# A change to a kernel

A Trainium2 kernel in raw Bass for eight cores. Each change is traced through the code before it is run; then its result is given, and at the end why.

## The inputs

From the reference program:

~~~python
D_MODEL = 1024
BATCH = 8
SEQ = 2048
DEPTH = 2
PLE_DIM = 256
HEAD_DIM = 64
DA_HEADS = 4
DA_V = 2 * HEAD_DIM
DA_QK = DA_HEADS * 2 * HEAD_DIM
DA_WIDTH = DA_HEADS * DA_V
MLA_HEADS = 8
MLA_NOPE = 64
MLA_ROPE = 32
MLA_V = 64
MLA_Q_RANK = 256
MLA_KV_RANK = 128
MLA_WIDTH = MLA_HEADS * MLA_V
SW_HEADS = 8
SW_KV_HEADS = 2
SW_GROUP = SW_HEADS // SW_KV_HEADS
SW_WINDOW = 128
SW_WIDTH = SW_HEADS * HEAD_DIM
N_BRANCHES = 3
REL_BUCKETS = 32
REL_MAX_DIST = 128
BIAS_HEADS = DA_HEADS + SW_HEADS
Q_BLOCK = 128
ROPE_THETA = 10000.0
EPS = 1e-6
NEG = -1e30
IN_SIZES = (DA_QK, DA_QK, DA_WIDTH, DA_WIDTH,
            MLA_Q_RANK, MLA_KV_RANK, MLA_ROPE, MLA_WIDTH,
            SW_HEADS * HEAD_DIM, SW_KV_HEADS * HEAD_DIM, SW_KV_HEADS * HEAD_DIM, SW_WIDTH,
            N_BRANCHES * D_MODEL)
IN_TOTAL = sum(IN_SIZES)
def setup_inputs(seed: int = 0) -> dict:
    key = jax.random.key(seed)
    ks = jax.random.split(key, 24)
    f32 = jnp.float32
    def nrm(k, shape, scale):
        return jax.random.normal(k, shape, f32) * scale
    def gain(k, shape):
        return 1.0 + 0.05 * jax.random.normal(k, shape, f32)
    start = jax.random.randint(ks[2], (BATCH, 1), 0, 4096, dtype=jnp.int32)
    positions = start + jnp.arange(SEQ, dtype=jnp.int32)[None, :]
    return {
        "x": nrm(ks[0], (BATCH, SEQ, D_MODEL), 1.0),
        "p": nrm(ks[1], (DEPTH, BATCH, SEQ, PLE_DIM), 1.0),
        "positions": positions,
        "rel_bias": nrm(ks[3], (REL_BUCKETS, BIAS_HEADS), 0.3),
        "norm_pre": gain(ks[4], (DEPTH, D_MODEL)),
        "norm_post": gain(ks[5], (DEPTH, D_MODEL)),
        "w_in": nrm(ks[6], (DEPTH, D_MODEL, IN_TOTAL), D_MODEL ** -0.5),
        "da_lambda": nrm(ks[7], (DEPTH, 4, HEAD_DIM), 0.1),
        "da_subln": gain(ks[8], (DEPTH, DA_V)),
        "mla_q_norm": gain(ks[9], (DEPTH, MLA_Q_RANK)),
        "mla_w_qb": nrm(ks[10], (DEPTH, MLA_Q_RANK, MLA_HEADS * (MLA_NOPE + MLA_ROPE)), MLA_Q_RANK ** -0.5),
        "mla_kv_norm": gain(ks[11], (DEPTH, MLA_KV_RANK)),
        "mla_w_kvb": nrm(ks[12], (DEPTH, MLA_KV_RANK, MLA_HEADS * (MLA_NOPE + MLA_V)), MLA_KV_RANK ** -0.5),
        "sw_sinks": nrm(ks[13], (DEPTH, SW_HEADS), 0.5),
        "w_br_a": nrm(ks[14], (DEPTH, DA_WIDTH, D_MODEL), DA_WIDTH ** -0.5),
        "w_br_b": nrm(ks[15], (DEPTH, MLA_WIDTH, D_MODEL), MLA_WIDTH ** -0.5),
        "w_br_c": nrm(ks[16], (DEPTH, SW_WIDTH, D_MODEL), SW_WIDTH ** -0.5),
        "w_out": nrm(ks[17], (DEPTH, D_MODEL, D_MODEL), D_MODEL ** -0.5),
        "w_ple_gate": nrm(ks[18], (DEPTH, D_MODEL, D_MODEL), D_MODEL ** -0.5),
        "w_ple_proj": nrm(ks[19], (DEPTH, PLE_DIM, D_MODEL), PLE_DIM ** -0.5),
    }
~~~

## The kernel

This version passes the check below. Parts that the changes do not touch are left out, as marked.

~~~python
import math
import numpy as np
import ml_dtypes
import concourse.bass as bass
import concourse.mybir as mybir
from concourse.ap import AP
from concourse.bass_utils import run_bass_kernel_spmd
F32 = mybir.dt.float32
BF16 = mybir.dt.bfloat16
I32 = mybir.dt.int32
U8 = mybir.dt.uint8
AF = mybir.ActivationFunctionType
ALU = mybir.AluOpType
S_ = 2048
D_ = 1024
NT = 16
NL = 2
EPS = 1e-6
NEG = -30000.0
IN_TOTAL = 7328
OFF = dict(a_q=0, a_k=512, a_v=1024, a_z=1536, b_lat=2048, b_z=2464,
           c_q=2976, c_k=3488, c_v=3616, c_z=3744, g=4256)
class Sem:
    def __init__(self, nc, name, seen):
        self.h = nc.alloc_semaphore(name)
        self.n = 0
        self.table = {}
        self.seen = seen.get(name, {})
        self.name = name
    def mark(self, *key, by=1):
        self.n += by
        self.table[key] = self.n
        return by
    def at(self, *key):
        return self.seen.get(key, 1)
def emit(seen):
    nc = bass.Bass("TRN2", target_bir_lowering=False)
    def DI(name, shape, dt):
        return nc.dram_tensor(name, list(shape), dt, kind="ExternalInput")
# ... lines 40 to 61 left out
    out_d = nc.dram_tensor("out", [S_, D_], F32, kind="ExternalOutput")
    scr_d = nc.dram_tensor("scr", [12, 383], F32, kind="Internal")
    ARENA = 212736
    arena = nc.alloc_sbuf_tensor("arena", [128, ARENA], U8)
    top = [0]
    peak = [0]
    def alloc(shape, dt, el):
        n = int(np.prod(shape))
        off = top[0]
        top[0] += (n * el + 63) // 64 * 64
        peak[0] = max(peak[0], top[0])
        assert top[0] <= ARENA, ("SBUF overflow", top[0])
        return view(off, shape, dt, el)
    def view(off, shape, dt, el):
        n = int(np.prod(shape))
        a = arena[:, off:off + n * el].bitcast(dt)
        if len(shape) == 2:
            a = a.rearrange("p (a b) -> p a b", b=shape[1])
        elif len(shape) == 3:
            a = a.rearrange("p (a b c) -> p a b c", b=shape[1], c=shape[2])
        return a
    def f32(*shape): return alloc(shape, F32, 4)
    def b16(*shape): return alloc(shape, BF16, 2)
    def i32(*shape): return alloc(shape, I32, 4)
    ps_t = nc.alloc_psum_tensor("ps", [128, 8, 512], F32)
    def PS(b, n=512): return ps_t[:, b, 0:n]
    def PSB(b): return ps_t[:, b, :].bitcast(BF16)
    def bcast_row(handle, off, n):
        return AP(handle, off, [[0, 128], [1, n]])
    sems = []
    def sem(name):
        s = Sem(nc, name, seen)
        sems.append(s)
        return s
# ... lines 96 to 102 left out
    s_row = sem("dma_rows")
# ... lines 104 to 121 left out
    s_th = sem("tanh_done")
    s_sz = sem("silu_done")
    s_u = sem("u_step")
    s_ut = sem("u_transposed")
    s_uc = sem("u_copied")
    s_kr = sem("krope_copied")
    s_rp = sem("rope_step")
    s_g = sem("gate_matmul")
    s_tg = sem("gate_tanh")
    s_ac = sem("merge_step")
    s_yo = sem("out_matmul")
    s_ysq = sem("out_square")
    s_t1 = sem("post_normed")
    s_xr = sem("x_plus")
    s_xb = sem("x_bf16")
    s_xt = sem("x_transposed")
    s_xc = sem("x_transpose_copied")
    s_pg = sem("ple_matmul")
    s_pt = sem("ple_tanh")
    s_pf = sem("ple_done")
    s_out = sem("dma_out")
    xres = f32(NT, D_)
    hT = b16(8, S_)
    UT_BASE = top[0]
    uT = b16(12, S_)
    ident = b16(128)
    cosT = f32(NT, 16)
    sinT = f32(NT, 16)
    cbias = f32(12)
    maskT = f32(128)
    Jsb = f32(128)
    stat = f32(128)
    stati = i32(16)
# ... lines 155 to 159 left out
    junk = b16(D_)
# ... lines 161 to 193 left out
    WQ = b16(8, 4, 128); WKV = b16(8, 256); WZc = b16(8, 128)
    ckT = b16(S_); cv = b16(NT, 2, 65); qT_c = b16(S_); up_c = b16(NT, 128)
    OcpC = [f32(4, 65), f32(4, 65)]
    sk = f32(8)
    szp_c = uT[:, 11, :].rearrange("p (a b) -> p a b", b=128)
    fTb = [hn[0].bitcast(F32), hn[1].bitcast(F32)]
    top[0] = m_s0
    y2 = b16(7, S_)
    m_m2 = top[0]
    WG = [b16(8, 3, 128), b16(8, 3, 128)]
    WB = [b16(4, 3, 128), b16(4, 3, 128)]
    acc = f32(512)
    Tsb = [hn[0].bitcast(F32), hn[1].bitcast(F32)]
    tmpm = junk.bitcast(F32)
    top[0] = m_m2
    Tg = f32(D_); t1 = f32(D_); x1b = b16(D_); x1T = b16(8, 128)
    wout = view(UT_BASE, (8, D_), BF16, 2)
    wpg = view(UT_BASE + 16384, (8, D_), BF16, 2)
    wpp = view(UT_BASE + 32768, (2, D_), BF16, 2)
    pTl = view(UT_BASE + 36864, (2, S_), BF16, 2)
    gpost = view(UT_BASE + 45056, (D_,), F32, 4)
    V2 = ps_t[:, 0:2, :].rearrange("p a b -> p (a b)")
    G2 = ps_t[:, 2:4, :].rearrange("p a b -> p (a b)")
    P2 = ps_t[:, 4:6, :].rearrange("p a b -> p (a b)")
    def lam_init(l): return 0.8 - 0.6 * math.exp(-0.3 * l)
    def geom(qb, j, band, span):
        i_lo = max(j, 4 * qb)
        i_hi = 4 * qb + 3 if band is None else min(4 * qb + 3, j + band)
        off = (i_lo - 4 * qb) * 128
        d_hi = min(i_hi, j + span - 1)
        nd = max(0, d_hi - i_lo + 1)
        return i_lo, i_hi, off, (i_hi - i_lo + 1) * 128, nd
    def blocks(qb, band):
        return list(range(0 if band is None else max(0, 4 * qb - band), 4 * qb + 4))
    def steps(stage):
        out = []
        band, span = {"a": (None, 2), "b": (None, 1), "c": (1, 2)}[stage]
        for hd in range(4 if stage == "a" else 8):
            for qb in range(4):
                for m in range(2 if stage == "a" else 1):
                    for j in blocks(qb, band):
                        out.append((hd, qb, m, j))
        return out
    STEP = {}
# ... lines 238 to 243 left out
    TPREV = {}
    used = [None, None]
    tk_ = 0
    TBUF = {}
# ... lines 248 to 255 left out
    BAR = {}
    def stage_end(h, e, *dma):
        BAR[e] = BAR.get(e, 0) + 1
        for s in dma:
            h.wait_ge(s.h, s.n)
        h.drain().then_inc(s_bar.h, 1)
        h.wait_ge(s_bar.h, 5 * BAR[e])
    def pe_attn(pe, l, st, hd, qb, m, qT, kT, p0, Kd, v, dv1, ocol, extra):
        band, span = {"a": (None, 2), "b": (None, 1), "c": (1, 2)}[st]
        js = blocks(qb, band)
        def scores(j):
            n = STEP[(l, st, hd, qb, m, j)]
            i_lo, i_hi, off, ncols, nd = geom(qb, j, band, span)
            if n >= 2:
                pe.wait_ge(s_P.h, s_P.at(n - 2))
            pe.matmul(PS(4 + n % 2)[:, off:off + ncols], kT[p0:p0 + Kd, j * 128:(j + 1) * 128],
                      qT[p0:p0 + Kd, qb * 512 + off:qb * 512 + off + ncols], start=True, stop=True
                      ).then_inc(s_S.h, s_S.mark(n))
# ... lines 274 to 277 left out
        for idx, j in enumerate(js):
# ... lines 279 to 283 left out
            for i in range(i_lo, i_hi + 1):
                mm = pe.matmul(PS(i % 4)[:, ocol:ocol + dv1], PTs[n % 2][:, (i - 4 * qb) * 128:(i - 4 * qb + 1) * 128],
                               v[:, j, :], start=False, stop=False, skip_group_check=True)
                if i == i_hi:
                    mm.then_inc(s_V.h, s_V.mark(n))
    def pe_program(pe):
        free = {}
        def bank(b):
            if b in free:
                s, k = free[b]
                pe.wait_ge(s.h, s.at(*k))
        def fm(l, nm, h_, w, M, src, nkc, evac):
            for tb in range(4):
                b = 6 + tb % 2
                bank(b)
                for kc in range(nkc):
                    lw = w[:, kc, :] if nkc > 1 else w
                    rhs = src[:, kc, tb * 512:(tb + 1) * 512] if nkc > 1 else src[:, tb * 512:(tb + 1) * 512]
                    mm = pe.matmul(PS(b)[0:M, :], lw, rhs, start=kc == 0, stop=kc == nkc - 1)
                mm.then_inc(s_pj.h, s_pj.mark(l, nm, h_, tb))
                free[b] = (evac, (l, nm, h_, tb))
        def tm(l, nm, h_, w, evac):
            for tg in range(4):
                b = 6 + tg % 2
                bank(b)
                for t4 in range(4):
                    t = tg * 4 + t4
                    for kc in range(8):
                        mm = pe.matmul(PS(b)[:, t4 * 128:(t4 + 1) * 128], hT[:, kc, t * 128:(t + 1) * 128], w[:, kc, :],
                                       start=kc == 0, stop=kc == 7)
                mm.then_inc(s_pj.h, s_pj.mark(l, nm, h_, tg))
                free[b] = (evac, (l, nm, h_, tg))
        def utr(l, st, hd, up):
            for t in range(NT):
                b = 6 + t % 2
                bank(b)
                if t == 0:
                    pe.wait_ge(s_u.h, s_u.at(l, st, hd, 15))
                pe.transpose(PSB(b)[:, 512:640], up[:, t, :], ident).then_inc(s_ut.h, s_ut.mark(l, st, hd, t))
                free[b] = (s_uc, (l, st, hd, t))
# ... lines 324 to 329 left out
        for l in range(NL):
# ... lines 331 to 348 left out
            def projA(hh):
                W = WAs[hh % 2]
                pe.wait_ge(s_w[hh % 2].h, s_w[hh % 2].at(l, "a", hh))
                fm(l, "aq", hh, W[:, :, 0, :], 128, hT, 8, s_ev)
                fm(l, "ak", hh, W[:, :, 1, :], 128, hT, 8, s_ea)
                tm(l, "av", hh, W[:, :, 2, :], s_ev)
            projA(0)
            for hd in range(4):
# ... lines 357 to 362 left out
                W = WAs[hd % 2]
# ... lines 364 to 379 left out
            for ps_ in range(2):
                for t in range(NT):
# ... lines 382 to 389 left out
                    for kc in range(8):
                        mm = pe.matmul(PS(b)[:, 0:416], hT[:, kc, t * 128:(t + 1) * 128], Wlat[:, kc, :], start=kc == 0, stop=kc == 7)
                    mm.then_inc(s_pj.h, s_pj.mark(l, "lat%d" % ps_, t))
                    if ps_ == 1:
                        b4 = 4 + t % 2
# ... lines 395 to 397 left out
                        for c in range(3):
                            pe.transpose(PSB(b4)[:, c * 128:(c + 1) * 128], hn[t % 2][:, c * 128:(c + 1) * 128], ident)
                        pe.transpose(PSB(b4)[0:96, 384:512], krt[:, 0:96], ident).then_inc(s_tr.h, s_tr.mark(l, "lat", t))
            stage_end(pe, "pe")
            free.clear()
            pe.wait_ge(s_w[1].h, s_w[1].at(l, "qb"))
            pe.wait_ge(s_w[2].h, s_w[2].at(l, "kvb"))
            for hd in range(8):
# ... lines 406 to 408 left out
                for tb in range(4):
                    b = 6 + tb % 2
                    bank(b)
                    for t4 in range(4):
                        t = tb * 4 + t4
                        for kc in range(2):
                            mm = pe.matmul(PS(b)[:, t4 * 96:(t4 + 1) * 96], qlatT[:, kc, t * 128:(t + 1) * 128],
                                           wqb[:, kc, hd * 96:(hd + 1) * 96], start=kc == 0, stop=kc == 1)
                    mm.then_inc(s_pj.h, s_pj.mark(l, "bq", hd, tb))
                    free[b] = (s_rp, (l, "q", hd, tb))
                    b4 = 4 + tb % 2
# ... lines 420 to 424 left out
                    for t4 in range(4):
                        mm = pe.transpose(PSB(b4)[0:96, t4 * 128:(t4 + 1) * 128], q_tm[:, t4, :], ident)
                    mm.then_inc(s_tr.h, s_tr.mark(l, "bq", hd, tb))
                fm(l, "bk", hd, wkvb[:, hd * 128:hd * 128 + 64], 64, kvlatT, 1, s_ea)
                for tg in range(2):
                    b = 6 + tg % 2
                    bank(b)
                    for t8 in range(8):
                        t = tg * 8 + t8
                        mm = pe.matmul(PS(b)[:, t8 * 64:(t8 + 1) * 64], kvlatT[:, t * 128:(t + 1) * 128],
                                       wkvb[:, hd * 128 + 64:hd * 128 + 128], start=True, stop=True)
                    mm.then_inc(s_pj.h, s_pj.mark(l, "bv", hd, tg))
                    free[b] = (s_ev, (l, "bv", hd, tg))
                for qb in range(4):
# ... lines 439 to 462 left out
            for c in range(8):
                wb = c % 2
                for tb in range(4):
                    for br in range(3):
                        pg = 2 * (n % 4)
                        if tb == 0 and br == 0:
                            pe.wait_ge(s_w[wb].h, s_w[wb].at(l, "m1", c))
                        if n >= 4:
                            pe.wait_ge(s_ac.h, s_ac.at(l, "prod", n - 4))
                        for kc in range(8):
                            pe.matmul(PS(pg), WG[wb][:, kc, br, :], hT[:, kc, tb * 512:(tb + 1) * 512], start=kc == 0, stop=kc == 7)
                        for kc in range(4):
                            mm = pe.matmul(PS(pg + 1), WB[wb][:, kc, br, :], uT[:, br * 4 + kc, tb * 512:(tb + 1) * 512],
                                           start=kc == 0, stop=kc == 3)
                        mm.then_inc(s_g.h, s_g.mark(l, n))
                        n += 1
            stage_end(pe, "pe")
            for i in range(3):
                pe.wait_ge(s_w[i].h, s_w[i].at(l, "m2", i))
            pe.wait_ge(s_w[3].h, s_w[3].at(l, "m2", 3))
            for t in range(NT):
                if t > 0:
                    pe.wait_ge(s_t1.h, s_t1.at(l, t - 1))
                for half in range(2):
                    for kc in range(8):
                        lhs = y2[:, kc, t * 128:(t + 1) * 128] if kc < 7 else hT[:, 0, t * 128:(t + 1) * 128]
                        mm = pe.matmul(PS(half), lhs, wout[:, kc, half * 512:(half + 1) * 512], start=kc == 0, stop=kc == 7)
                mm.then_inc(s_yo.h, s_yo.mark(l, t))
                pe.wait_ge(s_xb.h, s_xb.at(l, t))
                if t > 0:
                    pe.wait_ge(s_xc.h, s_xc.at(l, t - 1))
                for kc in range(8):
                    mm = pe.transpose(PSB(6)[:, kc * 128:(kc + 1) * 128], x1b[:, kc * 128:(kc + 1) * 128], ident)
                mm.then_inc(s_xt.h, s_xt.mark(l, t))
                pe.wait_ge(s_xc.h, s_xc.at(l, t))
                if t > 0:
                    pe.wait_ge(s_pf.h, s_pf.at(l, t - 1, "t1"))
                for half in range(2):
                    for kc in range(8):
                        pe.matmul(PS(2 + half), x1T[:, kc, :], wpg[:, kc, half * 512:(half + 1) * 512], start=kc == 0, stop=kc == 7)
                    for kc in range(2):
                        mm = pe.matmul(PS(4 + half), pTl[:, kc, t * 128:(t + 1) * 128], wpp[:, kc, half * 512:(half + 1) * 512],
                                       start=kc == 0, stop=kc == 1)
                mm.then_inc(s_pg.h, s_pg.mark(l, t))
            stage_end(pe, "pe")
    def act_attn(act, l, st, hd, qb, m, scale, cb):
        band, span = {"a": (None, 2), "b": (None, 1), "c": (1, 2)}[st]
        for j in blocks(qb, band):
            n = STEP[(l, st, hd, qb, m, j)]
            i_lo, i_hi, off, ncols, nd = geom(qb, j, band, span)
            pt = PTs[n % 2]
            if n >= 2:
                act.wait_ge(s_V.h, s_V.at(n - 2))
            if nd:
                act.wait_ge(s_T.h, s_T.at(n))
                ins = act.activation(out=pt[:, off:off + nd * 128], in_=tmpS[TBUF[n]][:, 0:nd * 128], func=AF.Exp)
            if ncols > nd * 128:
                o2 = off + nd * 128
                act.wait_ge(s_S.h, s_S.at(n))
                ins = act.activation(out=pt[:, o2:off + ncols], in_=PS(4 + n % 2)[:, o2:off + ncols], func=AF.Exp,
                                     scale=scale, bias=(cb if cb is not None else 0.0))
            ins.then_inc(s_P.h, s_P.mark(n))
    def act_program(act):
        def sz_tanh(l, nm, hd):
            for tg in range(4):
                act.wait_ge(s_pj.h, s_pj.at(l, nm, hd, tg))
                if tg >= 2:
                    act.wait_ge(s_sz.h, s_sz.at(l, nm, hd, tg - 2))
                act.activation(out=fTb[tg % 2], in_=PS(6 + tg % 2), func=AF.Tanh, scale=0.5
                               ).then_inc(s_th.h, s_th.mark(l, nm, hd, tg))
        def utr_copy(l, st, hd, kc):
            for t in range(NT):
                act.wait_ge(s_ut.h, s_ut.at(l, st, hd, t))
                act.activation(out=uT[:, kc, t * 128:(t + 1) * 128], in_=PSB(6 + t % 2)[:, 512:640], func=AF.Copy
                               ).then_inc(s_uc.h, s_uc.mark(l, st, hd, t))
        act.wait_ge(s_setv.h, s_setv.at("red"))
        act.activation(out=w1, in_=w2, func=AF.Sin, scale=0.5).then_inc(s_seta.h, s_seta.mark("s1"))
        act.wait_ge(s_setv.h, s_setv.at("abs"))
        act.activation(out=ang, in_=ang, func=AF.Sin, scale=-0.5, bias=halfpi[:, 0:1]).then_inc(s_seta.h, s_seta.mark("s2"))
        stage_end(act, "act")
        for l in range(NL):
# ... lines 544 to 550 left out
            for t in range(1, NT, 2):
                act.wait_ge(s_tr.h, s_tr.at(l, t))
                act.activation(out=hT[:, :, t * 128:(t + 1) * 128], in_=PSB(7).rearrange("p (a b) -> p a b", b=128),
                               func=AF.Copy).then_inc(s_hca.h, s_hca.mark(l, t))
            stage_end(act, "act")
            stage_end(act, "act")
            act.wait_ge(s_rp.h, s_rp.at(l, "lam0"))
            act.activation(out=stat[:, 38:40], in_=stat[:, 36:38], func=AF.Exp).then_inc(s_seta.h, s_seta.mark(l, "lam"))
            def kcopy(hh):
                for tb in range(4):
                    act.wait_ge(s_pj.h, s_pj.at(l, "ak", hh, tb))
                    act.activation(out=kT_a[:, tb * 512:(tb + 1) * 512], in_=PS(6 + tb % 2), func=AF.Copy
                                   ).then_inc(s_ea.h, s_ea.mark(l, "ak", hh, tb))
# ... lines 564 to 608 left out
            stage_end(act, "act")
            act.wait_ge(s_row.h, s_row.at(l, "sk"))
            act.activation(out=sk, in_=sk, func=AF.Exp).then_inc(s_seta.h, s_seta.mark(l, "sk"))
            for hd in range(8):
                if hd % 2 == 0:
                    sz_tanh(l, "cz", hd)
                for qb in range(4):
                    act_attn(act, l, "c", hd, qb, 0, 0.125, None)
                if hd % 2 == 1:
                    utr_copy(l, "c", hd, 8 + hd // 2)
            stage_end(act, "act")
            for n in range(96):
                act.wait_ge(s_g.h, s_g.at(l, n))
                if n >= 2:
                    act.wait_ge(s_ac.h, s_ac.at(l, "prod", n - 2))
                act.activation(out=Tsb[n % 2], in_=PS(2 * (n % 4)), func=AF.Tanh, scale=0.5).then_inc(s_tg.h, s_tg.mark(l, n))
            stage_end(act, "act")
            for t in range(NT):
                act.wait_ge(s_yo.h, s_yo.at(l, t))
                act.activation(out=junk, in_=V2, func=AF.Square, accum_out=stat[:, 0:1]).then_inc(s_ysq.h, s_ysq.mark(l, t))
                act.wait_ge(s_xr.h, s_xr.at(l, t))
                if t > 0:
                    act.wait_ge(s_xt.h, s_xt.at(l, t - 1))
                act.activation(out=x1b, in_=xres[:, t, :], func=AF.Copy).then_inc(s_xb.h, s_xb.mark(l, t))
                act.wait_ge(s_pg.h, s_pg.at(l, t))
                if t > 0:
                    act.wait_ge(s_pf.h, s_pf.at(l, t - 1, "t1"))
                act.activation(out=Tg, in_=G2, func=AF.Tanh, scale=0.5).then_inc(s_pt.h, s_pt.mark(l, t))
            stage_end(act, "act")
    def newton(dve, dst, src, n, scale, eps, sf):
        v = sf[:, 0:n]; c = sf[:, n:2 * n]; ti = stati[:, 0:n]
        dve.tensor_scalar(out=v, in0=src, scalar1=scale, scalar2=eps, op0=ALU.mult, op1=ALU.add).then_inc(s_nw.h, s_nw.mark())
        dve.wait_ge(s_nw.h, s_nw.n)
        dve.tensor_scalar(out=ti, in0=v.bitcast(I32), scalar1=1, scalar2=None, op0=ALU.logical_shift_right).then_inc(s_nw.h, s_nw.mark())
        dve.wait_ge(s_nw.h, s_nw.n)
        dve.tensor_scalar(out=ti, in0=ti, scalar1=-1.0, scalar2=float(0x5f3759df), op0=ALU.mult, op1=ALU.add).then_inc(s_nw.h, s_nw.mark())
        dve.wait_ge(s_nw.h, s_nw.n)
        dve.tensor_copy(out=dst, in_=ti.bitcast(F32)).then_inc(s_nw.h, s_nw.mark())
        for _ in range(3):
            dve.wait_ge(s_nw.h, s_nw.n)
            dve.tensor_tensor(out=c, in0=v, in1=dst, op=ALU.mult).then_inc(s_nw.h, s_nw.mark())
            dve.wait_ge(s_nw.h, s_nw.n)
            dve.tensor_tensor(out=c, in0=c, in1=dst, op=ALU.mult).then_inc(s_nw.h, s_nw.mark())
            dve.wait_ge(s_nw.h, s_nw.n)
            dve.tensor_scalar(out=c, in0=c, scalar1=-0.5, scalar2=1.5, op0=ALU.mult, op1=ALU.add).then_inc(s_nw.h, s_nw.mark())
            dve.wait_ge(s_nw.h, s_nw.n)
            dve.tensor_tensor(out=dst, in0=dst, in1=c, op=ALU.mult).then_inc(s_nw.h, s_nw.mark())
        dve.wait_ge(s_nw.h, s_nw.n)
    def dve_attn(dve, l, st, hd, qb, m, scale, bias):
        band, span = {"a": (None, 2), "b": (None, 1), "c": (1, 2)}[st]
        for j in blocks(qb, band):
            n = STEP[(l, st, hd, qb, m, j)]
            i_lo, i_hi, off, ncols, nd = geom(qb, j, band, span)
            if nd:
# ... lines 663 to 666 left out
                dve.scalar_tensor_tensor(out=tmpS[TBUF[n]][:, 0:nd * 128], in0=PS(4 + n % 2)[:, off:off + nd * 128], scalar=scale,
                                         in1=bias[:, c0:c0 + nd * 128], op0=ALU.mult, op1=ALU.add).then_inc(s_T.h, s_T.mark(n))
        return n
    def dve_program(dve):
        def own(key, ins, s=s_rp):
            return ins.then_inc(s.h, s.mark(*key))
        def copies(l, nm, h_, dst, M0, M1):
            for tb in range(4):
                dve.wait_ge(s_pj.h, s_pj.at(l, nm, h_, tb))
                dve.tensor_copy(out=dst[M0:M1, tb * 512:(tb + 1) * 512], in_=PS(6 + tb % 2)[M0:M1, :]
                                ).then_inc(s_ev.h, s_ev.mark(l, nm, h_, tb))
        def sz_mul(l, nm, hd, szp):
            for tg in range(4):
                dve.wait_ge(s_th.h, s_th.at(l, nm, hd, tg))
                dve.scalar_tensor_tensor(out=szp[:, tg * 4:(tg + 1) * 4, :].rearrange("p a b -> p (a b)"), in0=fTb[tg % 2], scalar=1.0,
                                         in1=PS(6 + tg % 2), op0=ALU.add, op1=ALU.mult).then_inc(s_sz.h, s_sz.mark(l, nm, hd, tg))
        def bc_out(l, st, hd, qb, n, Ocp, szp, up, sink):
            oc = Ocp[qb % 2]
# ... lines 685 to 687 left out
            dve.wait_ge(s_u.h, s_u.n)
            dve.tensor_copy(out=oc, in_=ps_t[:, 0:4, 0:65]).then_inc(s_O.h, s_O.mark(l, st, hd, qb))
            dve.wait_ge(s_O.h, s_O.n)
            if qb < 3:
                dve.memset(ps_t[:, 0:4, 0:65], 0.0).then_inc(s_Oz.h, s_Oz.mark(l, st, hd, qb + 1))
            if sink is not None:
                dve.tensor_scalar(out=rr[:, 0:4], in0=oc[:, :, 64], scalar1=sink, scalar2=None, op0=ALU.add
# ... lines 695 to 714 left out
        MAGIC = 12582912.0
        C1 = 6.28125
        C2 = 2.0 * math.pi - 6.28125
        dve.wait_ge(s_setv.h, s_setv.n)
        dve.tensor_scalar(out=w1, in0=ang, scalar1=1.0 / (2.0 * math.pi), scalar2=MAGIC, op0=ALU.mult, op1=ALU.add).then_inc(s_setv.h, s_setv.mark("r0"))
        dve.wait_ge(s_setv.h, s_setv.n)
        dve.tensor_scalar(out=w1, in0=w1, scalar1=-MAGIC, scalar2=None, op0=ALU.add).then_inc(s_setv.h, s_setv.mark("r1"))
        dve.wait_ge(s_setv.h, s_setv.n)
        dve.scalar_tensor_tensor(out=w2, in0=w1, scalar=-C1, in1=ang, op0=ALU.mult, op1=ALU.add).then_inc(s_setv.h, s_setv.mark("r2"))
        dve.wait_ge(s_setv.h, s_setv.n)
        dve.scalar_tensor_tensor(out=w2, in0=w1, scalar=-C2, in1=w2, op0=ALU.mult, op1=ALU.add).then_inc(s_setv.h, s_setv.mark("red"))
        dve.wait_ge(s_setv.h, s_setv.n)
        dve.tensor_scalar(out=ang, in0=w2, scalar1=-1.0, scalar2=None, op0=ALU.mult).then_inc(s_setv.h, s_setv.mark("neg"))
        dve.wait_ge(s_setv.h, s_setv.n)
        dve.tensor_tensor(out=ang, in0=ang, in1=w2, op=ALU.max).then_inc(s_setv.h, s_setv.mark("abs"))
# ... lines 730 to 739 left out
        for l in range(NL):
# ... lines 741 to 772 left out
            def qv(hh):
                copies(l, "aq", hh, qT_a, 0, 128)
                for tg in range(4):
                    dve.wait_ge(s_pj.h, s_pj.at(l, "av", hh, tg))
                    dve.tensor_copy(out=v_a[:, tg * 4:(tg + 1) * 4, 0:128], in_=PS(6 + tg % 2).rearrange("p (a b) -> p a b", b=128)
                                    ).then_inc(s_ev.h, s_ev.mark(l, "av", hh, tg))
            qv(0)
            for hd in range(4):
                dve.memset(ps_t[:, 0:4, 0:258], 0.0).then_inc(s_Oz.h, s_Oz.mark(l, "a", hd, 0))
                for qb in range(4):
# ... lines 783 to 792 left out
                    for i4 in range(4):
                        dve.wait_ge(s_nw.h, s_nw.n)
                        t = qb * 4 + i4
                        O = oc[:, i4, :]
# ... lines 797 to 834 left out
            dve.memset(vm_b[:, :, 64:65], 2.0)
            dve.wait_ge(s_sq.h, s_sq.at(l, "lat", NT - 1))
            newton(dve, stat[:, 16:32], stat[:, 0:16], 16, 1.0 / 256.0, EPS, stat[:, 64:96])
            newton(dve, rkv, stat[:, 42:58], 16, 1.0 / 128.0, EPS, rkvs)
            dve.wait_ge(s_row.h, s_row.at(l, "gkv"))
            for t in range(NT):
                p6 = PS(6 + t % 2)
# ... lines 842 to 856 left out
                dve.tensor_tensor(out=krt[:, 64:80], in0=a_, in1=b_, op=ALU.subtract)
                dve.tensor_tensor(out=krt[:, 80:96], in0=c_, in1=d_, op=ALU.add).then_inc(s_rp.h, s_rp.mark(l, "k", t, "out"))
            stage_end(dve, "dve")
            for hd in range(8):
# ... lines 861 to 881 left out
                for tg in range(2):
                    dve.wait_ge(s_pj.h, s_pj.at(l, "bv", hd, tg))
                    dve.tensor_copy(out=vm_b[:, tg * 8:(tg + 1) * 8, 0:64], in_=PS(6 + tg % 2).rearrange("p (a b) -> p a b", b=64)
                                    ).then_inc(s_ev.h, s_ev.mark(l, "bv", hd, tg))
                dve.memset(ps_t[:, 0:4, 0:65], 0.0).then_inc(s_Oz.h, s_Oz.mark(l, "b", hd, 0))
                for qb in range(4):
                    n = dve_attn(dve, l, "b", hd, qb, 0, 96.0 ** -0.5, maskT)
# ... lines 889 to 891 left out
            dve.wait_ge(s_seta.h, s_seta.at(l, "sk"))
            dve.tensor_scalar(out=sk, in0=sk, scalar1=2.0, scalar2=None, op0=ALU.mult).then_inc(s_rp.h, s_rp.mark(l, "sk"))
            dve.wait_ge(s_rp.h, s_rp.n)
            copies(l, "ck", 0, ckT, 0, 128)
# ... lines 896 to 899 left out
            for hd in range(8):
# ... lines 901 to 903 left out
                copies(l, "cq", hd, qT_c, kvh * 64, kvh * 64 + 64)
                dve.memset(ps_t[:, 0:4, 0:65], 0.0).then_inc(s_Oz.h, s_Oz.mark(l, "c", hd, 0))
                for qb in range(4):
                    n = dve_attn(dve, l, "c", hd, qb, 0, 0.125, biasT[:, 4 + hd, :])
# ... lines 908 to 910 left out
            for c in range(8):
                for tb in range(4):
                    for br in range(3):
                        pb = PS(2 * (n % 4) + 1)
                        dve.wait_ge(s_tg.h, s_tg.at(l, n))
                        dve.wait_ge(s_ac.h, s_ac.n)
                        dve.scalar_tensor_tensor(out=(acc if br == 0 else tmpm), in0=Tsb[n % 2], scalar=1.0, in1=pb, op0=ALU.add, op1=ALU.mult
                                                 ).then_inc(s_ac.h, s_ac.mark(l, "prod", n))
                        if br > 0:
                            dve.wait_ge(s_ac.h, s_ac.n)
                        if br == 1:
                            dve.tensor_tensor(out=acc, in0=acc, in1=tmpm, op=ALU.add).then_inc(s_ac.h, s_ac.mark(l, "acc", n))
                        if br == 2:
                            dst = y2[:, c, tb * 512:(tb + 1) * 512] if c < 7 else hT[:, 0, tb * 512:(tb + 1) * 512]
                            dve.tensor_tensor(out=dst, in0=acc, in1=tmpm, op=ALU.add).then_inc(s_ac.h, s_ac.mark(l, "acc", n))
                        n += 1
            stage_end(dve, "dve")
            dve.wait_ge(s_row.h, s_row.at(l, "gpost"))
            for t in range(NT):
                dve.wait_ge(s_ysq.h, s_ysq.at(l, t))
                newton(dve, stat[:, 16:17], stat[:, 0:1], 1, 1.0 / D_, 4.0 * EPS, stat[:, 64:66])
                if t > 0:
                    dve.wait_ge(s_pf.h, s_pf.at(l, t - 1, "x"))
                dve.scalar_tensor_tensor(out=t1, in0=V2, scalar=stat[:, 16:17], in1=gpost, op0=ALU.mult, op1=ALU.mult
                                         ).then_inc(s_t1.h, s_t1.mark(l, t))
                dve.wait_ge(s_xt.h, s_xt.at(l, t))
                dve.tensor_copy(out=x1T, in_=PSB(6).rearrange("p (a b) -> p a b", b=128)).then_inc(s_xc.h, s_xc.mark(l, t))
                dve.wait_ge(s_pt.h, s_pt.at(l, t))
                dve.scalar_tensor_tensor(out=t1, in0=Tg, scalar=1.0, in1=P2, op0=ALU.add, op1=ALU.mult).then_inc(s_pf.h, s_pf.mark(l, t, "t1"))
                dve.wait_ge(s_pf.h, s_pf.n)
                dve.scalar_tensor_tensor(out=xres[:, t, :], in0=t1, scalar=0.5, in1=xres[:, t, :], op0=ALU.mult, op1=ALU.add
                                         ).then_inc(s_pf.h, s_pf.mark(l, t, "x"))
            stage_end(dve, "dve")
    def pool_program(pool):
        def w_in(dst, l, c0, ncols):
            return pool.dma_start(out=dst, in_=AP(win_d, l * D_ * IN_TOTAL + c0, [[IN_TOTAL, 128], [128 * IN_TOTAL, 8], [1, ncols]]))
        def rows(dst, handle, base, stride, nkc, c0, ncols):
            return pool.dma_start(out=dst, in_=AP(handle, base + c0, [[stride, 128], [128 * stride, nkc], [1, ncols]]))
        stage_end(pool, "pool")
        for l in range(NL):
            stage_end(pool, "pool")
            stage_end(pool, "pool")
            def load_WA(hh):
                for wi, key in enumerate(("a_q", "a_k", "a_v", "a_z")):
                    w_in(WAs[hh % 2][:, :, wi, :], l, OFF[key] + hh * 128, 128
                         ).then_inc(s_w[hh % 2].h, s_w[hh % 2].mark(l, "a", hh, by=16))
            load_WA(0)
            for hd in range(4):
                if hd + 1 < 4:
                    if hd >= 1:
                        pool.wait_ge(s_ut.h, s_ut.at(l, "a", hd - 1, 3))
                    load_WA(hd + 1)
            stage_end(pool, "pool", s_w[0], s_w[1])
            w_in(Wlat, l, OFF["b_lat"], 416).then_inc(s_w[0].h, s_w[0].mark(l, "lat", by=16))
            rows(wqb, wqb_d, l * 256 * 768, 768, 2, 0, 768).then_inc(s_w[1].h, s_w[1].mark(l, "qb", by=16))
            pool.dma_start(out=wkvb, in_=AP(wkvb_d, l * 128 * 1024, [[1024, 128], [1, 1024]])).then_inc(s_w[2].h, s_w[2].mark(l, "kvb", by=16))
            stage_end(pool, "pool", s_w[0], s_w[1], s_w[2])
            for hd in range(8):
                if hd % 2 == 0:
                    if hd > 0:
                        pool.wait_ge(s_pj.h, s_pj.at(l, "bz", hd - 2, 3))
                    w_in(WZb, l, OFF["b_z"] + hd * 64, 128).then_inc(s_w[3].h, s_w[3].mark(l, "bz", hd, by=16))
                if hd > 0:
                    pool.wait_ge(s_V.h, s_V.at(STEP[(l, "b", hd - 1, 3, 0, 15)]))
                pool.tensor_copy(out=kT_b[64:96, :], in_=kropeT[64:96, :]).then_inc(s_kr.h, s_kr.mark(l, hd))
            stage_end(pool, "pool", s_w[3])
            for kvh in range(2):
                for g in range(4):
                    w_in(WQ[:, :, g, kvh * 64:(kvh + 1) * 64], l, OFF["c_q"] + kvh * 256 + g * 64, 64
                         ).then_inc(s_w[1].h, s_w[1].mark(l, "cq", by=16))
            w_in(WKV, l, OFF["c_k"], 256).then_inc(s_w[0].h, s_w[0].mark(l, "ckv", by=16))
            for hd in range(0, 8, 2):
                if hd > 0:
                    pool.wait_ge(s_pj.h, s_pj.at(l, "cz", hd - 2, 3))
                w_in(WZc, l, OFF["c_z"] + hd * 64, 128).then_inc(s_w[2].h, s_w[2].mark(l, "cz", hd, by=16))
            stage_end(pool, "pool", s_w[0], s_w[1], s_w[2])
            for c in range(8):
                wb = c % 2
                if c >= 2:
                    pool.wait_ge(s_g.h, s_g.at(l, 12 * (c - 2) + 11))
                for br in range(3):
                    w_in(WG[wb][:, :, br, :], l, OFF["g"] + br * 1024 + c * 128, 128).then_inc(s_w[wb].h, s_w[wb].mark(l, "m1", c, by=16))
                    rows(WB[wb][:, :, br, :], wbr_d[br], l * 512 * D_, D_, 4, c * 128, 128
                         ).then_inc(s_w[wb].h, s_w[wb].mark(l, "m1", c, by=16))
            stage_end(pool, "pool", s_w[0], s_w[1])
            for half in range(2):
                rows(wout[:, :, half * 512:(half + 1) * 512], wout_d, l * D_ * D_, D_, 8, half * 512, 512
                     ).then_inc(s_w[0].h, s_w[0].mark(l, "m2", 0, by=16))
            for half in range(2):
                rows(wpg[:, :, half * 512:(half + 1) * 512], wpg_d, l * D_ * D_, D_, 8, half * 512, 512
                     ).then_inc(s_w[1].h, s_w[1].mark(l, "m2", 1, by=16))
            for half in range(2):
                rows(wpp[:, :, half * 512:(half + 1) * 512], wpp_d, l * 256 * D_, D_, 2, half * 512, 512
                     ).then_inc(s_w[2].h, s_w[2].mark(l, "m2", 2, by=16))
            for half in range(2):
                pool.dma_start(out=pTl[:, :, half * 1024:(half + 1) * 1024],
                               in_=AP(pT_d, l * 256 * S_ + half * 1024, [[S_, 128], [128 * S_, 2], [1, 1024]])
                               ).then_inc(s_w[3].h, s_w[3].mark(l, "m2", 3, by=16))
            for t in range(NT):
                pool.wait_ge(s_t1.h, s_t1.at(l, t))
                pool.tensor_tensor(out=xres[:, t, :], in0=xres[:, t, :], in1=t1, op=ALU.add).then_inc(s_xr.h, s_xr.mark(l, t))
            stage_end(pool, "pool", s_w[0], s_w[1], s_w[2], s_w[3])
    def sp_program(sp):
        def const(out, in_):
            sp.dma_start(out=out, in_=in_).then_inc(s_const.h, s_const.mark("all", by=16))
        const(ident, ident_d.ap())
        const(cbias, bcast_row(relb_d, 31 * 12, 12))
        const(tab33[0:32, :], relb_d.ap())
        const(ohsb[0:33, :, :], oh_d.ap().rearrange("t b r -> b t r"))
        const(Jsb, J_d.ap())
        const(posi, pos_d.ap())
        const(invf, invf_d.ap())
        for t in range(NT):
            sp.dma_start(out=xres[:, t, :], in_=x_d.ap()[t * 128:(t + 1) * 128, :]).then_inc(s_x.h, s_x.mark("all", by=16))
        sp.wait_ge(s_setv.h, s_setv.at("tv"))
        sp.dma_start(out=scr_d.ap(), in_=tvec[0:12, :]).then_inc(s_scr.h, s_scr.mark("t", by=16))
        stage_end(sp, "sp", s_scr)
        def row(l, key, out, in_):
            sp.dma_start(out=out, in_=in_).then_inc(s_row.h, s_row.mark(l, key, by=16))
        for l in range(NL):
            row(l, "gpre", gpre, bcast_row(npre_d, l * D_, D_))
            stage_end(sp, "sp", s_row)
            row(l, "thk", Thk, AP(scr_d, 0, [[1, 128], [383, 12], [1, 256]]))
            stage_end(sp, "sp", s_row)
            row(l, "lamb", lamb, bcast_row(lam_d, l * 256, 256))
            row(l, "gsub", gsub, bcast_row(subln_d, l * 128, 128))
            stage_end(sp, "sp", s_row)
            row(l, "gq", gq, bcast_row(qn_d, l * 256, 256))
            row(l, "gkv", gkv, bcast_row(kvn_d, l * 128, 128))
            stage_end(sp, "sp", s_row)
            stage_end(sp, "sp")
            row(l, "sk", sk, bcast_row(sink_d, l * 8, 8))
            stage_end(sp, "sp", s_row)
            stage_end(sp, "sp")
            row(l, "gpost", gpost, bcast_row(npost_d, l * D_, D_))
            if l == NL - 1:
                for t in range(NT):
                    sp.wait_ge(s_pf.h, s_pf.at(l, t, "x"))
                    sp.dma_start(out=out_d.ap()[t * 128:(t + 1) * 128, :], in_=xres[:, t, :]).then_inc(s_out.h, s_out.mark(t, by=16))
                sp.wait_ge(s_out.h, s_out.n)
            stage_end(sp, "sp", s_row)
    with nc.Block() as block:
        @block.tensor
        def _(h): pe_program(h)
        @block.scalar
        def _(h): act_program(h)
        @block.vector
        def _(h): dve_program(h)
        @block.gpsimd
        def _(h): pool_program(h)
        @block.sync
        def _(h): sp_program(h)
    return nc, {s.name: s.table for s in sems}
def build():
    return emit(emit({})[1])[0]
def _t5_bucket_np(n):
    n = np.maximum(n, 0)
    nf = np.maximum(n, 1).astype(np.float32)
    large = 16 + (np.log(nf / np.float32(16)) / np.float32(math.log(8.0)) * np.float32(16)).astype(np.int32)
    large = np.minimum(large, 31)
    return np.where(n < 16, n, large)
def host_consts():
    ident = np.eye(128, dtype=np.float32).astype(ml_dtypes.bfloat16)
    J = np.ascontiguousarray(np.eye(128, dtype=np.float32)[::-1])
# ... lines 1075 to 1087 left out
    half = 16
    invf = np.power(np.float32(10000.0), -(np.arange(half, dtype=np.float32) / np.float32(half))).astype(np.float32)
    invf = np.ascontiguousarray(np.broadcast_to(invf[None, :], (128, 16)))
    return dict(ident=ident, J=J, oh=oh, invf=invf)
# ... lines 1092 to 1109 left out
_NC_CACHE = {}
def kernel(**inputs):
    if "nc" not in _NC_CACHE:
        _NC_CACHE["nc"] = build()
    nc = _NC_CACHE["nc"]
    maps = prep_inputs(inputs)
    res = run_bass_kernel_spmd(nc, maps, core_ids=list(range(8)))
    out = np.stack([np.asarray(r["out"]) for r in res.results], axis=0)
    return out.astype(np.float32)
~~~

## The check

Each version is built for the chip and then run in the instruction-level simulator with its race detector on. The run must end, and the outputs must be finite and agree with the reference within bounds. A version can fail by a data race, a semaphore race, a deadlock, NaN or inf, wrong values, a read of memory that it has not written, or a refusal by the build. The simulator fills memory that was never written with NaN and refuses most reads of bytes that still belong to an earlier tile.

## Change 1, to the kernel above

~~~diff
--- before.py
+++ after.py
@@ -134,8 +134,8 @@
     s_t1 = sem("post_normed")
     s_xr = sem("x_plus")
     s_xb = sem("x_bf16")
-    s_xt = sem("x_transposed")
-    s_xc = sem("x_transpose_copied")
+    s_xt = [sem("dma_x_transposed_%d" % i) for i in range(2)]
+    s_vv = sem("row_scale_step")
     s_pg = sem("ple_matmul")
     s_pt = sem("ple_tanh")
     s_pf = sem("ple_done")
@@ -206,15 +206,15 @@
     Tsb = [hn[0].bitcast(F32), hn[1].bitcast(F32)]
     tmpm = junk.bitcast(F32)
     top[0] = m_m2
-    Tg = f32(D_); t1 = f32(D_); x1b = b16(D_); x1T = b16(8, 128)
+    Tg = f32(D_); t1 = f32(D_); x1b = [b16(D_), b16(D_)]; x1T = [b16(8, 128), b16(8, 128)]
     wout = view(UT_BASE, (8, D_), BF16, 2)
     wpg = view(UT_BASE + 16384, (8, D_), BF16, 2)
     wpp = view(UT_BASE + 32768, (2, D_), BF16, 2)
     pTl = view(UT_BASE + 36864, (2, S_), BF16, 2)
     gpost = view(UT_BASE + 45056, (D_,), F32, 4)
-    V2 = ps_t[:, 0:2, :].rearrange("p a b -> p (a b)")
-    G2 = ps_t[:, 2:4, :].rearrange("p a b -> p (a b)")
-    P2 = ps_t[:, 4:6, :].rearrange("p a b -> p (a b)")
+    V2 = [ps_t[:, 0:2, :].rearrange("p a b -> p (a b)"), ps_t[:, 2:4, :].rearrange("p a b -> p (a b)")]
+    G2 = ps_t[:, 4:6, :].rearrange("p a b -> p (a b)")
+    P2 = ps_t[:, 6:8, :].rearrange("p a b -> p (a b)")
     def lam_init(l): return 0.8 - 0.6 * math.exp(-0.3 * l)
     def geom(qb, j, band, span):
         i_lo = max(j, 4 * qb)
@@ -480,30 +480,30 @@
             for i in range(3):
                 pe.wait_ge(s_w[i].h, s_w[i].at(l, "m2", i))
             pe.wait_ge(s_w[3].h, s_w[3].at(l, "m2", 3))
-            for t in range(NT):
-                if t > 0:
-                    pe.wait_ge(s_t1.h, s_t1.at(l, t - 1))
+            def v_tile(t):
+                if t >= 2:
+                    pe.wait_ge(s_t1.h, s_t1.at(l, t - 2))
                 for half in range(2):
                     for kc in range(8):
                         lhs = y2[:, kc, t * 128:(t + 1) * 128] if kc < 7 else hT[:, 0, t * 128:(t + 1) * 128]
-                        mm = pe.matmul(PS(half), lhs, wout[:, kc, half * 512:(half + 1) * 512], start=kc == 0, stop=kc == 7)
+                        mm = pe.matmul(PS(2 * (t % 2) + half), lhs, wout[:, kc, half * 512:(half + 1) * 512], start=kc == 0, stop=kc == 7)
                 mm.then_inc(s_yo.h, s_yo.mark(l, t))
-                pe.wait_ge(s_xb.h, s_xb.at(l, t))
-                if t > 0:
-                    pe.wait_ge(s_xc.h, s_xc.at(l, t - 1))
-                for kc in range(8):
-                    mm = pe.transpose(PSB(6)[:, kc * 128:(kc + 1) * 128], x1b[:, kc * 128:(kc + 1) * 128], ident)
-                mm.then_inc(s_xt.h, s_xt.mark(l, t))
-                pe.wait_ge(s_xc.h, s_xc.at(l, t))
+            v_tile(0)
+            v_tile(1)
+            for t in range(NT):
                 if t > 0:
                     pe.wait_ge(s_pf.h, s_pf.at(l, t - 1, "t1"))
                 for half in range(2):
+                    for kc in range(2):
+                        pe.matmul(PS(6 + half), pTl[:, kc, t * 128:(t + 1) * 128], wpp[:, kc, half * 512:(half + 1) * 512],
+                                  start=kc == 0, stop=kc == 1)
+                pe.wait_ge(s_xt[t % 2].h, s_xt[t % 2].at(l, t))
+                for half in range(2):
                     for kc in range(8):
-                        pe.matmul(PS(2 + half), x1T[:, kc, :], wpg[:, kc, half * 512:(half + 1) * 512], start=kc == 0, stop=kc == 7)
-                    for kc in range(2):
-                        mm = pe.matmul(PS(4 + half), pTl[:, kc, t * 128:(t + 1) * 128], wpp[:, kc, half * 512:(half + 1) * 512],
-                                       start=kc == 0, stop=kc == 1)
+                        mm = pe.matmul(PS(4 + half), x1T[t % 2][:, kc, :], wpg[:, kc, half * 512:(half + 1) * 512], start=kc == 0, stop=kc == 7)
                 mm.then_inc(s_pg.h, s_pg.mark(l, t))
+                if t + 2 < NT:
+                    v_tile(t + 2)
             stage_end(pe, "pe")
     def act_attn(act, l, st, hd, qb, m, scale, cb):
         band, span = {"a": (None, 2), "b": (None, 1), "c": (1, 2)}[st]
@@ -623,17 +623,24 @@
                     act.wait_ge(s_ac.h, s_ac.at(l, "prod", n - 2))
                 act.activation(out=Tsb[n % 2], in_=PS(2 * (n % 4)), func=AF.Tanh, scale=0.5).then_inc(s_tg.h, s_tg.mark(l, n))
             stage_end(act, "act")
+            def a_in(t):
+                act.wait_ge(s_yo.h, s_yo.at(l, t))
+                if t > 0:
+                    act.wait_ge(s_ysq.h, s_ysq.n)
+                act.activation(out=junk, in_=V2[t % 2], func=AF.Square, accum_out=stat[:, t % 2:t % 2 + 1]).then_inc(s_ysq.h, s_ysq.mark(l, t))
+                act.wait_ge(s_xr.h, s_xr.at(l, t))
+                if t >= 2:
+                    act.wait_ge(s_xt[t % 2].h, s_xt[t % 2].at(l, t - 2))
+                act.activation(out=x1b[t % 2], in_=xres[:, t, :], func=AF.Copy).then_inc(s_xb.h, s_xb.mark(l, t))
+            a_in(0)
+            a_in(1)
             for t in range(NT):
-                act.wait_ge(s_yo.h, s_yo.at(l, t))
-                act.activation(out=junk, in_=V2, func=AF.Square, accum_out=stat[:, 0:1]).then_inc(s_ysq.h, s_ysq.mark(l, t))
-                act.wait_ge(s_xr.h, s_xr.at(l, t))
-                if t > 0:
-                    act.wait_ge(s_xt.h, s_xt.at(l, t - 1))
-                act.activation(out=x1b, in_=xres[:, t, :], func=AF.Copy).then_inc(s_xb.h, s_xb.mark(l, t))
                 act.wait_ge(s_pg.h, s_pg.at(l, t))
                 if t > 0:
                     act.wait_ge(s_pf.h, s_pf.at(l, t - 1, "t1"))
                 act.activation(out=Tg, in_=G2, func=AF.Tanh, scale=0.5).then_inc(s_pt.h, s_pt.mark(l, t))
+                if t + 2 < NT:
+                    a_in(t + 2)
             stage_end(act, "act")
     def newton(dve, dst, src, n, scale, eps, sf):
         v = sf[:, 0:n]; c = sf[:, n:2 * n]; ti = stati[:, 0:n]
@@ -926,20 +933,41 @@
                         n += 1
             stage_end(dve, "dve")
             dve.wait_ge(s_row.h, s_row.at(l, "gpost"))
+            def d_in(t):
+                y = stat[:, 16:17]; v = stat[:, 64:65]; c = stat[:, 65:66]
+                dve.wait_ge(s_ysq.h, s_ysq.at(l, t))
+                dve.tensor_scalar(out=v, in0=stat[:, t % 2:t % 2 + 1], scalar1=1.0 / D_, scalar2=4.0 * EPS, op0=ALU.mult, op1=ALU.add
+                                  ).then_inc(s_vv.h, s_vv.mark())
+                dve.wait_ge(s_vv.h, s_vv.n)
+                dve.tensor_scalar(out=stati[:, 0:1], in0=v.bitcast(I32), scalar1=1, scalar2=None, op0=ALU.logical_shift_right
+                                  ).then_inc(s_vv.h, s_vv.mark())
+                dve.tensor_scalar(out=v, in0=v, scalar1=-0.5, scalar2=None, op0=ALU.mult).then_inc(s_vv.h, s_vv.mark())
+                dve.wait_ge(s_vv.h, s_vv.n)
+                dve.tensor_scalar(out=y.bitcast(I32), in0=stati[:, 0:1], scalar1=-1.0, scalar2=float(0x5f3759df), op0=ALU.mult, op1=ALU.add
+                                  ).then_inc(s_vv.h, s_vv.mark())
+                for _ in range(3):
+                    dve.wait_ge(s_vv.h, s_vv.n)
+                    dve.scalar_tensor_tensor(out=c, in0=y, scalar=v, in1=y, op0=ALU.mult, op1=ALU.mult).then_inc(s_vv.h, s_vv.mark())
+                    dve.wait_ge(s_vv.h, s_vv.n)
+                    dve.scalar_tensor_tensor(out=y, in0=c, scalar=1.5, in1=y, op0=ALU.add, op1=ALU.mult).then_inc(s_vv.h, s_vv.mark())
+                dve.wait_ge(s_vv.h, s_vv.n)
+                dve.scalar_tensor_tensor(out=t1, in0=V2[t % 2], scalar=y, in1=gpost, op0=ALU.mult, op1=ALU.mult
+                                         ).then_inc(s_t1.h, s_t1.mark(l, t))
+                dve.wait_ge(s_t1.h, s_t1.n)
+                dve.tensor_tensor(out=xres[:, t, :], in0=xres[:, t, :], in1=t1, op=ALU.add).then_inc(s_xr.h, s_xr.mark(l, t))
+                dve.wait_ge(s_xr.h, s_xr.n)
+            d_in(0)
+            d_in(1)
             for t in range(NT):
-                dve.wait_ge(s_ysq.h, s_ysq.at(l, t))
-                newton(dve, stat[:, 16:17], stat[:, 0:1], 1, 1.0 / D_, 4.0 * EPS, stat[:, 64:66])
-                if t > 0:
-                    dve.wait_ge(s_pf.h, s_pf.at(l, t - 1, "x"))
-                dve.scalar_tensor_tensor(out=t1, in0=V2, scalar=stat[:, 16:17], in1=gpost, op0=ALU.mult, op1=ALU.mult
-                                         ).then_inc(s_t1.h, s_t1.mark(l, t))
-                dve.wait_ge(s_xt.h, s_xt.at(l, t))
-                dve.tensor_copy(out=x1T, in_=PSB(6).rearrange("p (a b) -> p a b", b=128)).then_inc(s_xc.h, s_xc.mark(l, t))
                 dve.wait_ge(s_pt.h, s_pt.at(l, t))
                 dve.scalar_tensor_tensor(out=t1, in0=Tg, scalar=1.0, in1=P2, op0=ALU.add, op1=ALU.mult).then_inc(s_pf.h, s_pf.mark(l, t, "t1"))
                 dve.wait_ge(s_pf.h, s_pf.n)
+                dve.wait_ge(s_xb.h, s_xb.at(l, t))
                 dve.scalar_tensor_tensor(out=xres[:, t, :], in0=t1, scalar=0.5, in1=xres[:, t, :], op0=ALU.mult, op1=ALU.add
                                          ).then_inc(s_pf.h, s_pf.mark(l, t, "x"))
+                dve.wait_ge(s_pf.h, s_pf.n)
+                if t + 2 < NT:
+                    d_in(t + 2)
             stage_end(dve, "dve")
     def pool_program(pool):
         def w_in(dst, l, c0, ncols):
@@ -1006,9 +1034,6 @@
                 pool.dma_start(out=pTl[:, :, half * 1024:(half + 1) * 1024],
                                in_=AP(pT_d, l * 256 * S_ + half * 1024, [[S_, 128], [128 * S_, 2], [1, 1024]])
                                ).then_inc(s_w[3].h, s_w[3].mark(l, "m2", 3, by=16))
-            for t in range(NT):
-                pool.wait_ge(s_t1.h, s_t1.at(l, t))
-                pool.tensor_tensor(out=xres[:, t, :], in0=xres[:, t, :], in1=t1, op=ALU.add).then_inc(s_xr.h, s_xr.mark(l, t))
             stage_end(pool, "pool", s_w[0], s_w[1], s_w[2], s_w[3])
     def sp_program(sp):
         def const(out, in_):
@@ -1043,12 +1068,19 @@
             stage_end(sp, "sp", s_row)
             stage_end(sp, "sp")
             row(l, "gpost", gpost, bcast_row(npost_d, l * D_, D_))
+            for t in range(NT + 2):
+                if t < NT:
+                    sp.wait_ge(s_xb.h, s_xb.at(l, t))
+                    if t >= 2:
+                        sp.wait_ge(s_pg.h, s_pg.at(l, t - 2))
+                    sp.dma_start_transpose(out=x1T[t % 2], in_=x1b[t % 2]).then_inc(s_xt[t % 2].h, s_xt[t % 2].mark(l, t, by=16))
+                if l == NL - 1 and t >= 2:
+                    sp.wait_ge(s_pf.h, s_pf.at(l, t - 2, "x"))
+                    sp.dma_start(out=out_d.ap()[(t - 2) * 128:(t - 1) * 128, :], in_=xres[:, t - 2, :]
+                                 ).then_inc(s_out.h, s_out.mark(t - 2, by=16))
             if l == NL - 1:
-                for t in range(NT):
-                    sp.wait_ge(s_pf.h, s_pf.at(l, t, "x"))
-                    sp.dma_start(out=out_d.ap()[t * 128:(t + 1) * 128, :], in_=xres[:, t, :]).then_inc(s_out.h, s_out.mark(t, by=16))
                 sp.wait_ge(s_out.h, s_out.n)
-            stage_end(sp, "sp", s_row)
+            stage_end(sp, "sp", s_row, s_xt[0], s_xt[1])
     with nc.Block() as block:
         @block.tensor
         def _(h): pe_program(h)
~~~

### Trace

1. Hunks in order.
 - Semaphores: `s_xt` becomes two, `dma_x_transposed_0/1`. `s_xc` goes, `s_vv` comes.
 - Views: `x1b` and `x1T` become pairs. `V2` becomes a pair on banks 0-1 and 2-3. `G2` moves to banks 4-5 and `P2` to 6-7.
 - PE: `v_tile(t)` runs two tiles ahead, the PE transposes are removed, and the `wpp` product comes before the `wpg` product.
 - ACT: `a_in(t)` runs two tiles ahead, with statistics in `stat` column t % 2.
 - DVE: `d_in(t)` replaces `newton`, writes `t1` and adds to `xres`.
 - Pool: the `xres` addition loop is removed.
 - SP: `dma_start_transpose` per tile, output stores two tiles behind, and `s_xt` in the final barrier.

2. Space. From `m_m2`: Tg 4096, t1 4096, x1b 2 x 2048, x1T 2 x 2048, in all 16384 bytes. The merge stage at the same base takes WG 12288, WB 6144 and acc 2048, in all 20480. The peak does not rise. `gpost` ends at UT_BASE + 49152, exactly the size of `uT`, so nothing new overlaps the weights.

3. Legality of the transpose. `sp.dma_start_transpose(out=x1T[t % 2], in_=x1b[t % 2])` reads [128, 1024] bf16 in SBUF and writes [128, 8, 128] bf16 in SBUF. The Trainium skill (DMA: Bandwidth & Descriptors) asks for SP or ACT, a 2-byte dtype, a partition count that is a multiple of 16, an SBUF destination and 32-byte alignment. Offsets are multiples of 64 within the arena, and the rest holds. PE wants `x1T[:, kc, :]` to hold features kc*128..+127 on partitions and tokens along the row. Transposing 1024 columns into 8 blocks of 128 gives that, if the builder takes a 3-D output with block as the middle dim. The Trainium skill does not say how the output dims are ordered, so this stays a residual risk. All transposes come from SP, one stream, so the corruption between two streams does not arise.

4. First trips, by hand.
 - PE: v_tile(0) to banks 0-1 gives yo(0); v_tile(1) to banks 2-3 gives yo(1); then tile 0's `wpp` to banks 6-7, and a wait for xt[0] = 16 in layer 0.
 - ACT: a_in(0) waits yo(0), squares, signals ysq(0), waits xr(0).
 - DVE: d_in(0) takes ysq(0), makes t1(0), xr(0), then d_in(1) waits ysq(1).
 - ACT writes x1b[0], xb(0); a_in(1) follows with ysq(1), then xr(1) from DVE, then xb(1).
 - SP transposes tiles 0 and 1. PE gets xt[0], does `wpg` to banks 4-5, pg(0), then v_tile(2), whose wait t1(0) is met.
 - ACT: Tanh, pt(0), then a_in(2): yo(2), ysq(2), wait xr(2).
 - DVE: pt(0), pf(0,"t1"), xb(0), pf(0,"x"), d_in(2), xr(2). ACT goes on with xb(2).
 The chain moves; no cycle appears here.

5. Does SP's order stop it? At t = 2 SP waits xb(2) and pg(0), transposes, then waits pf(0,"x"), which DVE gives before d_in(2), hence before xb(2). At t = 9: xb(9), pg(7), transpose, pf(7,"x"); DVE signals that before d_in(9), on which xb(9) depends. At t = 16 and 17 no transpose is issued, and stores 14 and 15 wait pf(14,"x") and pf(15,"x"). Those come from tiles already transposed. PE's t = 15 has no v_tile; ACT and DVE likewise skip `t + 2 < NT`. Counts reach `s_out.n` = 256. No deadlock.

6. Buffers reused two tiles later.
 - V2 parity: v_tile(t) waits t1(t-2). DVE read V2 for t1(t-2) after ysq(t-2), so ACT's read is before it too.
 - `stat[:, t % 2]`: a_in(t) waits yo(t), which follows t1(t-2), after DVE's read of that column.
 - x1b[t % 2]: ACT waits xt(t-2) at its full 16-multiple before rewriting.
 - x1T[t % 2]: SP waits pg(t-2), after PE's last read.
 - P2: PE waits pf(t-1,"t1"). G2 lies behind the same wait, which followed pt(t-1), so the Tanh has read it.
 - Tg: ACT's wait on pf(t-1,"t1") covers DVE's read.

7. Bank collisions: with tile t in G2/P2, PE may write only banks 4-7, or the V2 pair whose t1 is done. Banks are disjoint from any live read of the other V2 pair. P2 is written before xt arrives, but only after pf(t-1,"t1"). Each `start=kc == 0` chain owns a whole bank, and the `pg` increment sits on the last matmul, which the tensor engine page says completes in program order.

8. Semaphores. Each `s_xt` parity has at most one DMA outstanding: tile t+2's issue needs xb(t+2), after ACT's wait on xt(t), and pg(t), after PE's wait. In layer 0 tile 14 brings sem 0 to 128; SP's `stage_end` waits both, and layer 1 continues from 128. The `.n` waits are all on the engine that marks: `s_ysq` ACT, `s_vv`, `s_t1`, `s_xr` and `s_pf` DVE, `s_xt` SP. `s_vv.mark()` reuses the empty key, but nobody calls `at` on it.

9. xres. Removed from Pool: the wait t1(t) and its add; Pool's last barrier now waits only on weight DMAs. DVE adds after `wait_ge(s_t1.h, s_t1.n)`, ACT reads after xr(t), and the final write waits `s_xb.at(l, t)`, protecting that read. The output store waits pf(t,"x"). `t1` is now DVE-only, with a completed wait between each write and the next use: xr before the next d_in or gated product, pf("x") before d_in(t+2).

10. The new root. v = ms + 4 eps; `stati` = bits >> 1; v becomes -0.5 v; y = magic minus `stati`, written through an I32 view; c = y*v*y = -0.5 v y²; y = (c + 1.5) y. That is the same Newton step, three times. Column 64 is v, 65 is c, 16 is y; no overlap with columns 0 and 1.

11. Is there a gap inside `d_in`? The shift reads `v`, and the next instruction, `tensor_scalar(out=v, in0=v, scalar1=-0.5 ...)`, writes it with no wait between. It is a write after a read on one engine. The VectorE page warns only of same-engine read-after-write, and states the queue is strict FIFO, with the next op not starting until the pipe empties, though an op that is not held starts earlier. Each lane of the later op has to read the same single element before writing it, behind the earlier op's read. The following wait on `s_vv.n` covers both outputs before y. Values are safe; whether the detector demands a wait here is not shown.

12. ACT neighbours: consecutive Squares share `junk`, guarded by `wait_ge(s_ysq.h, s_ysq.n)`. The x1b copy and the Tanh write different buffers.

13. Partly omitted lines of act_program cannot be inspected for leftover names; the printed uses of `s_xc` are all removed and those of `s_xt` are rewritten.

14. Weighing. No certain fault was found. The riskiest new access is the transposing DMA into x1T, closed against reuse by `pe.wait_ge(s_xt[t % 2].h, ...)` and `sp.wait_ge(s_pg.h, s_pg.at(l, t - 2))`. The unwaited overwrite of `v` comes second as a possible race report, and the output layout third as possible wrong values or a refusal. The forecast is a pass.

Verdict before the run: it passes the check (chance of passing: 76 in 100).

### Result

The version passed the check. It also gave the right result on a Trainium2 chip.

## Why change 1 passed

A near version failed with a data race:

~~~text
RaceCondition: Single-core race (core 0)
WRITE(arena) without proper synchronization with prior op READ(arena) which is DVE instruction #2388, but this WRITE is only synchronized with DVE instructions through #2387.
Prior Instruction I-35415 : DVE TensorScalarPtr out=[dt.float32@arena_set+14336:[[53184, 128], [1, 1024]]] in=[dt.float32@arena_set+47584:[[53184, 128], [1, 1024]], 0.5, dt.float32@arena_set+14336:[[53184, 128], [1, 1024]]] op0=AluOpType.mult reverse0=False op1=AluOpType.add reverse1=False apply_transpose=False is_tensor_scalar_addr=False is_scalar_tensor_tensor=True is_tensor_tensor_scan=False negate_second_output=False  update:S[ple_done]++1
[cut]
~~~

From that version to this one:

~~~diff
--- before.py
+++ after.py
@@ -966,6 +966,6 @@
                 dve.scalar_tensor_tensor(out=xres[:, t, :], in0=t1, scalar=0.5, in1=xres[:, t, :], op0=ALU.mult, op1=ALU.add
                                          ).then_inc(s_pf.h, s_pf.mark(l, t, "x"))
+                dve.wait_ge(s_pf.h, s_pf.n)
                 if t + 2 < NT:
-                    dve.wait_ge(s_pf.h, s_pf.n)
                     d_in(t + 2)
             stage_end(dve, "dve")
~~~

The easiest place to break was `t1`, which DVE alone now reads and writes. In the loop the `ple_done` "x" instruction reads `t1`, and the next writer is either `d_in(t + 2)` or, at t = 14, the next trip's `in0=Tg` product (after t = 15 only `stage_end` follows). The line that holds is the unconditional `dve.wait_ge(s_pf.h, s_pf.n)` after it.

The near version put that wait inside `if t + 2 < NT:`, so t = 14 and 15 skipped it. Its message names the read: output offset 14336 = 14 × 1024, so `xres[:, 14, :]`, with `ple_done` as its semaphore and `t1` at 47584 as input. The write is cut off. It is likely the t = 15 product into `t1`: that product had waited only for `s_pt`, which reaches back to `s_pf` "t1" of t = 14, consistent with "through #2387". The old loop waited for `s_pf.at(l, t - 1, "x")` before its first write of `t1` in each later trip.

The rule comes from the message: this overwrite needed a wait on the read's completion, even on one engine. The VectorE page warns of same-engine read-after-write, not of this order. The near version on a chip: not run.

The trace in hindsight. Step 9 decided it, but only in part: its "pf("x") before d_in(t+2)" covers t = 0 to 13. It never names the pair at t = 14 and 15, where no `d_in` follows and the same wait is what keeps the t = 15 product safe.

False step: 11, "The VectorE page ... states the queue is strict FIFO". The VectorE page does not say that; the TensorE and PSUM pages do.

The result settles step 3's doubt about the output layout, on simulator and chip, and step 11's about the detector: it accepted the unwaited overwrite of `v`. Why it accepted that but not the near version's pair is not printed. Step 13 rested on left-out lines.

To carry over. When a loop reuses one buffer on one engine and a prefetch call is conditional, check the last trips, where the call is skipped, for a wait between the last read and the next trip's write.
